# A change to a kernel

A Trainium2 kernel in raw Bass. Each change is traced through the code before it is run; then its result is given, and at the end why.

## The inputs

From the reference program:

~~~python
D_MODEL = 1024
BATCH = 1
SEQ = 512
DEPTH = 1
CHUNK = 64
DN_HEADS = 8
DN_HEAD_DIM = 128
DN_WIDTH = DN_HEADS * DN_HEAD_DIM
CONV_WIDTH = 4
AT_HEADS = 8
AT_HEAD_DIM = 64
AT_WIDTH = AT_HEADS * AT_HEAD_DIM
LEFT_CHUNKS = 8
BAND = LEFT_CHUNKS + 1
REL_CLIP = 256
N_EXPERTS = 64
TOP_K = 6
EXPERT_DIM = 256
SHARED_DIM = 256
ROUTED_SCALE = 2.5
MOE_BLOCK = 128
ALPHA = (2 * DEPTH) ** 0.25
BETA_INIT = (8 * DEPTH) ** -0.25
LN_EPS = 1e-5
RMS_EPS = 1e-6
L2_EPS = 1e-6
NEG_INF = -1e30
_IN_SPLITS = (DN_WIDTH, DN_WIDTH, DN_WIDTH, DN_WIDTH, DN_HEADS, DN_HEADS,
              AT_WIDTH, AT_WIDTH, AT_WIDTH, D_MODEL, D_MODEL)
IN_COLS = sum(_IN_SPLITS)
SPLIT_POINTS = tuple(int(v) for v in np.cumsum(_IN_SPLITS)[:-1])
kernel_name = "hybrid_deltanet_chunkattn_moe_deepnorm"
_drawn_inputs = setup_inputs
def setup_inputs(seed: int = 0) -> dict:
    key = jax.random.key(seed)
    ks = jax.random.split(key, 24)
    L, D = DEPTH, D_MODEL
    nrm = jax.random.normal
    dt = jnp.exp(jax.random.uniform(ks[4], (L, DN_HEADS)) * (math.log(0.1) - math.log(0.001))
                 + math.log(0.001))
    return {
        'x': nrm(ks[0], (BATCH, SEQ, D), jnp.float32),
        'w_in': nrm(ks[1], (L, D, IN_COLS), jnp.float32) * D ** -0.5,
        'conv_w': nrm(ks[2], (L, CONV_WIDTH, 3 * DN_WIDTH), jnp.float32) * CONV_WIDTH ** -0.5,
        'a_log': jnp.log(jax.random.uniform(ks[3], (L, DN_HEADS), jnp.float32, 1.0, 16.0)),
        'dt_bias': dt + jnp.log(-jnp.expm1(-dt)),
        'dn_norm_w': 1.0 + 0.02 * nrm(ks[5], (L, DN_HEAD_DIM), jnp.float32),
        'rel_table': 0.5 * nrm(ks[6], (L, AT_HEADS, 2 * REL_CLIP + 1), jnp.float32),
        'w_branch_a': nrm(ks[7], (L, DN_WIDTH, D), jnp.float32) * DN_WIDTH ** -0.5,
        'w_branch_b': nrm(ks[8], (L, AT_WIDTH, D), jnp.float32) * AT_WIDTH ** -0.5,
        'w_out': nrm(ks[9], (L, D, D), jnp.float32) * D ** -0.5 * BETA_INIT,
        'ln1_g': 1.0 + 0.02 * nrm(ks[10], (L, D), jnp.float32),
        'ln1_b': 0.02 * nrm(ks[11], (L, D), jnp.float32),
        'router_w': nrm(ks[12], (L, D, N_EXPERTS), jnp.float32) * D ** -0.5,
        'router_bias': 0.01 * nrm(ks[13], (L, N_EXPERTS), jnp.float32),
        'expert_w_gate_up': nrm(ks[14], (L, N_EXPERTS, D, 2 * EXPERT_DIM), jnp.float32) * D ** -0.5,
        'expert_w_down': nrm(ks[15], (L, N_EXPERTS, EXPERT_DIM, D), jnp.float32)
                         * EXPERT_DIM ** -0.5 * BETA_INIT,
        'shared_w_gate_up': nrm(ks[16], (L, D, 2 * SHARED_DIM), jnp.float32) * D ** -0.5,
        'shared_w_down': nrm(ks[17], (L, SHARED_DIM, D), jnp.float32) * SHARED_DIM ** -0.5 * BETA_INIT,
        'ln2_g': 1.0 + 0.02 * nrm(ks[18], (L, D), jnp.float32),
        'ln2_b': 0.02 * nrm(ks[19], (L, D), jnp.float32),
    }
def setup_inputs(seed=0):
    import zlib
    import numpy as np
    out = dict(_drawn_inputs(seed))
    spreads = {}
    factors = {'dn_norm_w': 2.776, 'ln2_g': 2.908, 'ln2_b': 2.842}
    for name, (base, spread) in spreads.items():
        noise = np.random.default_rng([zlib.crc32(name.encode()), seed]).standard_normal(out[name].shape)
        drawn = base * np.exp(spread * noise) if base else spread * noise
        out[name] = __import__('jax').numpy.asarray(drawn.astype(out[name].dtype))
    for name, factor in factors.items():
        out[name] = (out[name] * factor).astype(out[name].dtype)
    return out
~~~

## The kernel

This version passes the check below. Parts that the changes do not touch are left out, as marked.

~~~python
from contextlib import ExitStack
import concourse.bass as bass
from concourse import mybir
F32 = mybir.dt.float32
BF16 = mybir.dt.bfloat16
I32 = mybir.dt.int32
ALU = mybir.AluOpType
ACT = mybir.ActivationFunctionType
AX = mybir.AxisListType
P = 128
D = 1024
SEQ = 512
KC = D // P
TT = SEQ // P
HEADS = 8
CONV = 4
LEVELS = 7
# ... lines 18 to 22 left out
NE = 64
TOPK = 6
ED = 256
BLK = 64
NBLK = SEQ // BLK
MAXOVER = SEQ * TOPK // BLK
GROUP = 4
LISTS = NE + MAXOVER + GROUP
OOB = float(1 << 20)
ROUTED_SCALE = 2.5
ALPHA = 2.0 ** 0.25
# ... lines 34 to 45 left out
class Memory:
    def __init__(self, nc, ctx):
        self.nc, self.ctx, self.allocated = nc, ctx, []
    def sb(self, name, shape, dt=F32):
        return self.ctx.enter_context(self.nc.sbuf_tensor(name, shape, dt))
    def sem(self, name):
        self.allocated.append(self.nc.alloc_semaphore(name))
        return self.allocated[-1]
    def sems(self, name, n):
        return [self.sem(f"{name}{i}") for i in range(n)]
def run_phase(nc, phase, *args):
    with ExitStack() as ctx:
        mem = Memory(nc, ctx)
# ... lines 59 to 61 left out
def setup_phase(nc, mem, T, ps, x, w_in, conv_w, a_log, dt_bias, dn_norm_w):
    zero_done = mem.sem("zero_done")
    const_ready = mem.sem("const_ready")
    pool_step = mem.sem("pool_step")
    x_in = mem.sem("x_in")
    small_in = mem.sem("small_in")
    ba_in = mem.sem("ba_in")
    xT_psum = mem.sem("xT_psum")
    xT_copied = mem.sem("xT_copied")
    ba_psum = mem.sem("ba_psum")
    ba_copied = mem.sem("ba_copied")
    cum_psum = mem.sem("cum_psum")
    gates_act = mem.sem("gates_act")
    gates_dve = mem.sem("gates_dve")
    gates_ready = mem.sem("gates_ready")
    cw_psum = mem.sem("cw_psum")
    cw_ready = mem.sem("cw_ready")
    ident, upper, ones = T["ident"], T["upper"], T["ones"]
    xs, xT, GT = T["x"], T["xT"], T["GT"]
# ... lines 81 to 85 left out
    with nc.Block() as block:
        @block.sync
        def _(sp):
            for t in range(TT):
                sp.dma_start(xs[:, t, :], x[0, t * P:(t + 1) * P, :]).then_inc(x_in, 16)
# ... lines 91 to 93 left out
        def _(pool):
            steps = 0
            nc.gpsimd.memset(ones[:, :], 1.0).then_inc(pool_step, 1)
            nc.gpsimd.memset(ident[:, :], 0.0).then_inc(pool_step, 1)
# ... lines 98 to 106 left out
            for l in range(LEVELS):
                b = 1 << l
                half = masks[:, l, :].rearrange("p (m r) -> p m r", r=2 * b)[:, :, b:2 * b]
                pool.wait_ge(pool_step, steps)
                nc.gpsimd.memset(half, 1.0).then_inc(pool_step, 1)
# ... lines 112 to 121 left out
        def _(pe):
# ... lines 123 to 131 left out
            nc.tensor.transpose(ps[7][:, 0:96], cw_rows[:, :], ident[0:96, 0:96]).then_inc(cw_psum, 1)
# ... lines 133 to 141 left out
            nc.tensor.matmul(ps[6][:, 0:32], ones[:, :], gw[:, 4, :], start=True, stop=True).then_inc(cum_psum, 1)
        @block.scalar
        def _(act):
# ... lines 145 to 148 left out
            for c in range(0, KC, 2):
                act.wait_ge(xT_psum, c + 1)
                nc.scalar.copy(xT[:, c, :], ps[c % 4][:, :]).then_inc(xT_copied, 1)
# ... lines 152 to 169 left out
        def _(dve):
            for c in range(1, KC, 2):
                dve.wait_ge(xT_psum, c + 1)
                dve.wait_ge(xT_copied, c)
                nc.vector.tensor_copy(xT[:, c, :], ps[c % 4][:, :]).then_inc(xT_copied, 1)
# ... lines 175 to 183 left out
            nc.vector.tensor_tensor(v(1), a_in, row(0), ALU.add).then_inc(gates_dve, 1)
# ... lines 185 to 188 left out
            nc.vector.tensor_scalar(gw[:, 3, :], gw[:, 3, :], 1.0, None, ALU.add).then_inc(gates_dve, 1)
            dve.wait_ge(gates_act, 4)
            nc.vector.scalar_tensor_tensor(out=gw[:, 2, :], in0=gw[:, 1, :], scalar=0.0, in1=gw[:, 5, :],
                                           op0=ALU.max, op1=ALU.add).then_inc(gates_dve, 1)
# ... lines 193 to 195 left out
            nc.vector.tensor_scalar(gw[:, 0, :], gw[:, 0, :], 1.0, None, ALU.add).then_inc(gates_dve, 1)
# ... lines 197 to 208 left out
def delta_phase(nc, mem, T, ps, w_in):
    S = mem.sem
# ... lines 211 to 243 left out
    y_ready = mem.sems("y_ready", LEVELS)
# ... lines 245 to 259 left out
    ident, upper, ones, masks = T["ident"], T["upper"], T["ones"], T["masks"]
    xT, GT, cw, dnT, eps = T["xT"], T["GT"], T["cw"], T["dnT"], T["eps"]
# ... lines 262 to 297 left out
    with nc.Block() as block:
# ... lines 299 to 310 left out
        def _(pe):
# ... lines 312 to 325 left out
            def body(h, fillers):
# ... lines 327 to 347 left out
                nc.tensor.matmul(ps[5][:, :], ones[:, :], ug[:, :, :], start=True, stop=True).then_inc(gcrow_psum, 1)
# ... lines 349 to 375 left out
                for l in range(1, LEVELS):
# ... lines 377 to 383 left out
                    pe.wait_ge(y_ready[l], now)
# ... lines 385 to 402 left out
                for n in range(TT):
                    at = slice(n * P, (n + 1) * P)
# ... lines 405 to 455 left out
        def _(act):
# ... lines 457 to 466 left out
            def body(h, last):
# ... lines 468 to 488 left out
                for l in range(1, LEVELS):
                    act.wait_ge(y_psum[l], now)
                    nc.scalar.copy(Y[:, :, :], tiles(ps[7])).then_inc(y_ready[l], 1)
# ... lines 492 to 511 left out
        def _(dve):
            def tap(g, k, head1):
# ... lines 514 to 520 left out
                else:
                    nc.vector.scalar_tensor_tensor(out=ch[:, g, k:SEQ], in0=ps[g % 2][:, 0:SEQ - k], scalar=w,
                                                   in1=ch[:, g, k:SEQ], op0=ALU.mult, op1=ALU.add).then_inc(tap_done[g][k], 1)
# ... lines 524 to 530 left out
            def body(h, last):
# ... lines 532 to 565 left out
                nc.vector.tensor_tensor(XT[:, :, :], all_tiles(ident[:, :]), LO[:, 0, :, :], ALU.subtract).then_inc(xt_ready[0], 1)
# ... lines 567 to 580 left out
                for n in range(TT):
                    if n < TT - 1:
# ... lines 583 to 585 left out
                        else:
                            dve.wait_ge(s_ready[n - 1], now)
                            nc.vector.scalar_tensor_tensor(out=St[:, n % 2, :], in0=St[:, (n - 1) % 2, :],
                                                           scalar=hc[:, 4, n:n + 1], in1=ps[6][:, 0:P],
                                                           op0=ALU.mult, op1=ALU.add).then_inc(s_ready[n], 1)
# ... lines 591 to 602 left out
def attention_phase(nc, mem, T, ps, w_in, rel_table, rel_scratch):
    S = mem.sem
# ... lines 605 to 626 left out
    ident, xT, aoT = T["ident"], T["xT"], T["aoT"]
# ... lines 628 to 641 left out
    with nc.Block() as block:
# ... lines 643 to 662 left out
        def _(pool):
# ... lines 664 to 670 left out
            with pool.Fori(1, PAIRS) as j:
                pool.wait_ge(sc_ready[1][TT - 1], j)
                nc.gpsimd.tensor_copy(bias_pair[:, :, :], bias[:, bass.ds(2 * j, 2), :]).then_inc(bp_ready, 1)
                pool.wait_ge(ao_psum[1], j)
                nc.gpsimd.tensor_copy(avh[:, :, :], av[:, :, bass.ds(j * P, P)]).then_inc(avh_ready, 1)
# ... lines 676 to 738 left out
        def _(act):
# ... lines 740 to 742 left out
            def body(j):
# ... lines 744 to 757 left out
                for e in range(2):
                    for kt in range(TT):
                        i = e * TT + kt
                        act.wait_ge(pt_psum[e][kt], now)
                        nc.scalar.copy(PT[:, i % 2, kt * P:SEQ], ps[4 + i % 2][:, kt * P:SEQ]).then_inc(pt_ready[e][kt], 1)
# ... lines 763 to 767 left out
        def _(dve):
# ... lines 769 to 775 left out
            def body(j):
                now = j + 1
                dve.wait_ge(bp_ready, now)
                for e in range(2):
                    for n in range(TT):
# ... lines 781 to 783 left out
                        nc.vector.tensor_tensor(sc[:, e, n, 0:L], ps[2 + n % 2][:, 0:L], bias_pair[:, e, 0:L][:, ::-1],
                                                ALU.add).then_inc(sc_ready[e][n], 1)
# ... lines 786 to 799 left out
def merge_phase(nc, mem, T, ps, w_in, w_a, w_b, w_out, ln_g, ln_b, x1_rows):
# ... lines 801 to 805 left out
    wo_in, ln_in = mem.sem("wo_in"), mem.sem("ln_in")
# ... lines 807 to 809 left out
        mem.sems(n, TT) for n in ("st_done", "ag_done", "ln_ln", "ln_rs", "ln_n", "ln_m", "ln_done"))
    x1_out = T["x1_out"]
    x1t_psum, x1t_ready = mem.sem("x1t_psum"), mem.sem("x1t_ready")
    xs, xT, dnT, aoT, ident, eps = T["x"], T["xT"], T["dnT"], T["aoT"], T["ident"], T["eps"]
# ... lines 814 to 822 left out
    HALF = D // 2
    with nc.Block() as block:
        @block.sync
        def _(sp):
            def load(p, k, start):
                src, at, n = sources[k]
# ... lines 829 to 842 left out
            for t in range(TT):
                sp.wait_ge(ln_done[t], 1)
                sp.dma_start(x1_rows[t * P:(t + 1) * P, :], xs[:, t, :]).then_inc(x1_out, 16)
# ... lines 846 to 879 left out
        def _(act):
# ... lines 881 to 898 left out
            for c in range(KC):
                act.wait_ge(x1t_psum, c + 1)
                nc.scalar.copy(xT[:, c, :], ps[c % 4][:, :]).then_inc(x1t_ready, 1)
        @block.gpsimd
        def _(pool):
            pool.wait_ge(ln_in, 32)
            for t in range(TT):
                pool.wait_ge(ln_m[t], 1)
                nc.gpsimd.tensor_tensor(xs[:, t, :], xs[:, t, :], b_row[:, :], ALU.add).then_inc(ln_done[t], 1)
        @block.vector
        def _(dve):
            def body(i):
                for p in range(2):
# ... lines 912 to 917 left out
                    nc.vector.tensor_tensor(mT[:, 2 * i + p, :], sg[:, p, 0, :], sg[:, p, 1, :], ALU.add).then_inc(merged[p], 1)
            with dve.Fori(0, KC // 2) as i:
                body(i)
            for t in range(TT):
                dve.wait_ge(mix_psum[t], 1)
                for half in range(2):
                    at = slice(half * HALF, (half + 1) * HALF)
                    nc.vector.scalar_tensor_tensor(out=xs[:, t, at], in0=xs[:, t, at], scalar=ALPHA, in1=ps[2 * t + half][:, :],
                                                   op0=ALU.mult, op1=ALU.add).then_inc(z_done[t], 1)
                for half in range(2):
                    dve.wait_ge(z_done[t], half + 1)
                    nc.vector.bn_stats(stats[:, t, half, :], xs[:, t, half * HALF:(half + 1) * HALF]).then_inc(st_done[t], 1)
# ... lines 930 to 937 left out
                nc.vector.tensor_tensor(xs[:, t, :], xs[:, t, :], g_row[:, :], ALU.mult).then_inc(ln_m[t], 1)
def route_phase(nc, mem, T, ps, router_w, router_bias, ws_gu, ws_down):
    S = mem.sem
# ... lines 941 to 945 left out
    vals_ready = S("vals_ready")
    ov_ready, ov_psum, ov_rows = S("ov_ready"), S("ov_psum"), S("ov_rows")
    sel_ready = mem.sems("sel_ready", 2)
# ... lines 949 to 964 stand in the diff
    topi = mem.sb("topi", [P, TT, 8], mybir.dt.uint32)
    topf = mem.sb("topf", [P, TT, 8])
    hot = mem.sb("hot", [P, TOPK, TT, NE])
    M = mem.sb("M", [P, TT, NE])
# ... lines 969 to 974 left out
    slot = mem.sb("slot", [P, NBLK + 1, BLK])
# ... lines 976 to 980 left out
    hit = mem.sb("hit", [P, NE, NBLK])
    groups = mem.sb("groups", [P, MAXOVER // GROUP + 1])
    ov = mem.sb("ov", [P, 8])
# ... lines 984 to 991 stand in the diff
    over_from = T["over_from"]
    tile_no = mem.sb("tile_no", [P, TT])
# ... lines 994 to 1000 stand in the diff
        @block.sync
        def _(sp):
            sp.dma_start(wr[:, :, :], router_w.rearrange("(c p) n -> p c n", p=P)).then_inc(r_in, 16)
            sp.dma_start(brow[:, :], router_bias.partition_broadcast(P)).then_inc(r_in, 16)
            sp.dma_start(wg[:, :, :], ws_gu.rearrange("(c p) n -> p c n", p=P)).then_inc(s_in, 16)
            sp.dma_start(wd[:, :, :], ws_down.rearrange("(c p) n -> p c n", p=P)).then_inc(s_in, 16)
# ... lines 1007 to 1010 left out
        def _(pool):
# ... lines 1012 to 1019 left out
            nc.gpsimd.tensor_tensor(strict[:, :], upper[:, :], ident[:, :], ALU.subtract).then_inc(gs, 1)
# ... lines 1021 to 1025 left out
        def _(pe):
# ... lines 1027 to 1033 left out
            for g in range(4):
                for c in range(KC):
                    mm = nc.tensor.matmul(ps[2 + g][:, :], wg[:, c, g * P:(g + 1) * P], xT[:, c, :],
# ... lines 1037 to 1040 left out
            for t in range(TT):
                for u in range(t):
                    nc.tensor.matmul(ps[0][:, t * NE:(t + 1) * NE], ones[:, :], M[:, u, :], start=(u == 0), stop=False)
                nc.tensor.matmul(ps[0][:, t * NE:(t + 1) * NE], strict[:, :], M[:, t, :], start=(t == 0), stop=True)
            for u in range(TT):
# ... lines 1046 to 1060 stand in the diff
            pe.wait_ge(vals_ready, 1)
# ... lines 1062 to 1072 stand in the diff
            with pe.Fori(0, turns) as i:
                for k in range(GROUP):
                    q = k % 2
                    e = pe.value_load(blk_e[0:1, bass.ds(GROUP * i + (NE + k), 1)], min_val=0, max_val=NE - 1)
                    pe.wait_ge(sel_ready[q], 2 * i + (BATCHES + k // 2 + 1))
                    for t in range(TT):
# ... lines 1079 to 1087 stand in the diff
            act.wait_ge(lg_psum, 1)
            nc.scalar.activation(score[:, :, :], ps[0][:, 0:TT * NE].rearrange("p (t n) -> p t n", n=NE),
                                 ACT.Sigmoid).then_inc(sc_done, 1)
            for k in range(2):
                act.wait_ge(sg_psum[k], 1)
                nc.scalar.activation(hT[:, k, :], ps[2 + k][:, :], ACT.Silu).then_inc(sg_act[k], 1)
        @block.vector
        def _(dve):
            step = [0]
            def then(instruction):
                step[0] += 1
                instruction.then_inc(rt, 1)
                dve.wait_ge(rt, step[0])
            dve.wait_ge(sc_done, 1)
            dve.wait_ge(r_in, 32)
            then(nc.vector.tensor_tensor(biased[:, :, :], score[:, :, :], by_expert(brow[:, :]), ALU.add))
            for t in range(TT):
                last = nc.vector.max(top[:, t, :], biased[:, t, :])
            then(last)
            for t in range(TT):
                last = nc.vector.max_index(topi[:, t, :], top[:, t, :], biased[:, t, :])
            then(last)
            then(nc.vector.tensor_copy(topf[:, :, :], topi[:, :, :]))
            dve.wait_ge(gs, 9)
# ... lines 1112 to 1119 stand in the diff
            then(nc.vector.tensor_tensor(M[:, :, :], hot[:, 0, :, :], hot[:, 1, :, :], ALU.add))
            for k in range(2, TOPK):
                last = nc.vector.tensor_tensor(M[:, :, :], M[:, :, :], hot[:, k, :, :], ALU.add)
                if k < TOPK - 1:
                    then(last)
            last.then_inc(m_ready, 1)
            flat = lambda a: a.rearrange("p t n -> p (t n)")
            then(nc.vector.scalar_tensor_tensor(out=flat(kidx[:, :, :]), in0=flat(hot[:, 2, :, :]), scalar=2.0,
                                                in1=flat(hot[:, 1, :, :]), op0=ALU.mult, op1=ALU.add))
            for k in range(3, TOPK):
                then(nc.vector.scalar_tensor_tensor(out=flat(kidx[:, :, :]), in0=flat(hot[:, k, :, :]), scalar=float(k),
                                                    in1=flat(kidx[:, :, :]), op0=ALU.mult, op1=ALU.add))
# ... lines 1132 to 1146 left out
            nc.vector.tensor_copy(vals[:, :, :, 6], rest[:, :, :]).then_inc(vals_ready, 1)
# ... lines 1148 to 1163 left out
            then(nc.vector.tensor_reduce(ov[:, 0:1], line(over[:, :, :]), AX.X, ALU.add))
            then(nc.vector.tensor_tensor(over[:, :, :], hit[:, :, :], b_of[:, :, :], ALU.mult))
            then(nc.vector.tensor_reduce(ov[:, 2:3], line(over[:, :, :]), AX.X, ALU.add))
            then(nc.vector.tensor_reduce(ov[:, 3:4], line(hit[:, :, :]), AX.X, ALU.add))
            then(nc.vector.tensor_scalar(ov[:, 3:4], ov[:, 3:4], -float(NBLK), float(NBLK), ALU.mult, ALU.add))
            nc.vector.tensor_tensor(ov[:, 1:2], ov[:, 2:3], ov[:, 3:4], ALU.add).then_inc(ov_ready, 1)
            then(nc.vector.tensor_scalar(groups[:, :], groups[:, :], incl[:, NE - 1, NBLK - 1:NBLK], None, ALU.is_le))
            then(nc.vector.tensor_reduce(ov[:, 4:5], groups[:, :], AX.X, ALU.add))
            then(nc.vector.tensor_copy(trips[:, :], ov[0:1, 4:5]))
            nc.vector.memset(over_from[:, 0:1], 0)
            then(nc.vector.tensor_copy(over_from[:, 1:NE + 1], incl[0:1, :, NBLK - 1]))
# ... lines 1175 to 1189 stand in the diff
            nc.vector.tensor_copy(blk_b[:, :], ps[3][0:1, P:2 * P]).then_inc(ov_rows, 1)
            def first_blocks(i, q):
                shape = [P, TT, AT_ONCE, BLK]
                where = posm[:, :, bass.ds(2 * AT_ONCE * i + AT_ONCE * q, AT_ONCE)]
                nc.vector.tensor_tensor(sel[:, q, :, :, :], slot[:, 0:1, :].unsqueeze(1).broadcast_to(shape),
# ... lines 1195 to 1197 left out
            with dve.Fori(1, BATCHES) as i:
# ... lines 1199 to 1203 left out
            def later(i, k):
                e = dve.value_load(blk_e[0:1, bass.ds(GROUP * i + (NE + k), 1)], min_val=0, max_val=NE - 1)
                b = dve.value_load(blk_b[0:1, bass.ds(GROUP * i + k, 1)], min_val=0, max_val=NBLK)
                nc.vector.tensor_tensor(sel[:, k % 2, :, 0, :], slot[:, bass.ds(b, 1), :].broadcast_to([P, TT, BLK]),
                                        posm[:, :, bass.ds(e, 1)].broadcast_to([P, TT, BLK]),
                                        ALU.is_equal).then_inc(sel_ready[k % 2], 1)
            with dve.Fori(0, turns) as i:
                for k in range(GROUP):
                    dve.wait_ge(sel_used[k % 2], 2 * i + (BATCHES + k // 2))
                    later(i, k)
# ... lines 1214 to 1224 stand in the diff
            then(nc.vector.tensor_scalar(work[:, 1, :], col(3), -OOB, OOB, ALU.mult, ALU.add))
            then(nc.vector.tensor_scalar(work[:, 2, :], col(2), 2.0, place[:, 2:3], ALU.mult, ALU.add))
            then(nc.vector.scalar_tensor_tensor(out=work[:, 2, :], in0=work[:, 0, :], scalar=2.0 * TOPK,
                                                in1=work[:, 2, :], op0=ALU.mult, op1=ALU.add))
            for a in range(2):
                part, every = slice(a * BLK, (a + 1) * BLK), bass.ds(a, NE // 2, 2)
                nc.vector.tensor_tensor(T["tok_idx"][part, :], work[part, 0, every], work[part, 1, every], ALU.add)
            nc.vector.tensor_tensor(T["tok_over"][:, :], work[:, 0, NE:LISTS], work[:, 1, NE:LISTS], ALU.add)
            nc.vector.tensor_tensor(T["row_idx"][:, :], work[:, 2, :], work[:, 1, :], ALU.add)
            then(nc.vector.tensor_tensor(T["slot_w"][:, :], col(4), col(5), ALU.add))
            nc.vector.tensor_tensor(T["slot_w"][:, :], T["slot_w"][:, :], col(6), ALU.add)
def experts_phase(nc, mem, T, ps, x1_rows, y_rows):
    PAIRS = GROUP // 2
    TURNS = NE // GROUP
# ... lines 1239 to 1250 left out
    y_ready = mem.sems("ey_ready", GROUP)
    col2_ready = mem.sems("col2_ready", GROUP)
    scattered = mem.sems("scattered", GROUP)
    blank = mem.sem("blank")
    first_over_col, over_col = mem.sem("first_over_col"), mem.sem("over_col")
    over_gathered = mem.sem("over_gathered")
    over_xt_psum, over_xt_ready = mem.sem("over_xt_psum"), mem.sem("over_xt_ready")
# ... lines 1258 to 1263 stand in the diff
    x1_out = T["x1_out"]
    xg = mem.sb("gathered_x", [P, PAIRS, D])
    xgT = mem.sb("gathered_xT", [P, PAIRS, KC, P])
    gate = mem.sb("gate", [P, 2, P])
    h = mem.sb("hidden", [P, 2, P])
    hT = mem.sb("hiddenT", [P, 2, P])
    y = mem.sb("expert_y", [P, GROUP, D // 2])
    col = mem.sb("tok_col", [P, PAIRS], I32)
    col2 = mem.sb("row_col", [P, GROUP], I32)
    xo = mem.sb("over_x", [BLK, D])
    xoT = mem.sb("over_xT", [P, KC, BLK])
    gate_o, h_o, hT_o = (mem.sb(n, [P, P]) for n in ("over_gate", "over_hidden", "over_hiddenT"))
# ... lines 1276 to 1281 stand in the diff
    def later_blocks(engine, i, s):
        return tuple(engine.value_load(over_from[0:1, bass.ds(GROUP * i + (s + k), 1)], min_val=0, max_val=MAXOVER)
                     for k in range(2))
    with nc.Block() as block:
        @block.sync
        def _(sp):
            with sp.Fori(1, TURNS) as i:
# ... lines 1289 to 1294 left out
        def _(pool):
            nc.gpsimd.memset(xg[:, :, :], 0.0).then_inc(blank, 1)
            nc.gpsimd.memset(xo[:, :], 0.0).then_inc(blank, 1)
            pool.wait_ge(x1_out, 16 * TT)
            pool.dma_start(yo[:, :], x1_rows[0:P, 0:D // 2]).then_inc(over_free, 16)
            pool.wait_ge(blank, 2)
            last_token, last_row = pool.to_reg(SEQ - 1), pool.to_reg(2 * SEQ * TOPK - 1)
            def gather(i, q, first=False):
# ... lines 1303 to 1306 left out
                nc.gpsimd.tensor_copy(col[:, q:q + 1], tok_idx[:, bass.ds(PAIRS * i + q, 1)]).then_inc(copied, 1)
                pool.wait_ge(x1_out, 16 * TT)
                pool.wait_ge(copied, 1 if first else i)
# ... lines 1310 to 1313 left out
            def scatter(i, s):
                k, now = block_at(i, s)
                pool.wait_ge(y_ready[k], now)
                nc.gpsimd.tensor_copy(col2[:, k:k + 1], row_idx[:, bass.ds(GROUP * i + s, 1)]).then_inc(col2_ready[k], 1)
# ... lines 1318 to 1323 left out
            def gather_later(j, now, first=False):
                copied = first_over_col if first else over_col
                nc.gpsimd.tensor_copy(col_o[:, :], tok_over[:, bass.ds(j, 1)]).then_inc(copied, 1)
                pool.wait_ge(x1_out, 16 * TT)
# ... lines 1328 to 1332 left out
            def later(i, s):
                start, end = later_blocks(pool, i, s)
                with pool.If(start < end):
                    with pool.Fori(start, end) as j:
# ... lines 1337 to 1339 left out
                        nc.gpsimd.tensor_copy(col2_o[:, :], row_idx[:, bass.ds(j + NE, 1)]).then_inc(over_col2, 1)
# ... lines 1341 to 1345 left out
            def turn(i, first=False, last=False):
                for s in range(GROUP):
                    later(i, s)
                    if not (first and s == 0):
                        scatter(i, s - 1)
                    if s % 2 == 0 and not last:
                        gather(i + 1, s // 2)
# ... lines 1353 to 1360 left out
            for k in range(GROUP):
                pool.wait_ge(scattered[k], 16 * TURNS)
# ... lines 1363 to 1366 left out
        def _(pe):
# ... lines 1368 to 1376 left out
            def gate_up_products(bank, x, k, part):
                for c in range(KC):
                    halves = wgu[:, k, c, :].rearrange("p (g a n) -> p a g n", g=2, a=2)
# ... lines 1380 to 1389 left out
            def later(i, s):
                start, end = later_blocks(pe, i, s)
                with pe.If(start < end):
                    with pe.Fori(start, end) as j:
# ... lines 1394 to 1402 left out
                        gate_up_products(shared, xoT, s, slice(0, BLK)).then_inc(over_gu_psum, 1)
                        pe.wait_ge(over_h, j + 1)
                        nc.tensor.transpose(shared[:, 0:P], h_o[:, :], ident[:, :]).then_inc(over_h_psum, 1)
                        pe.wait_ge(over_ht, j + 1)
                        down_products(shared, hT_o, s).then_inc(over_y_psum, 1)
            def gate_up(i, s, first=False):
# ... lines 1409 to 1413 left out
                if not first:
# ... lines 1415 to 1417 left out
            def hidden(i, s, first=False):
                k, now = block_at(i, s)
                pe.wait_ge(h_ready[k], now)
                nc.tensor.transpose(ps[4][:, k % 2 * P:k % 2 * P + P], h[:, k % 2, :], ident[:, :]).then_inc(h_psum[k], 1)
            def down(i, s, first=False):
                k, now = block_at(i, s)
                pe.wait_ge(dn_in[k], 16 * now)
                pe.wait_ge(ht_ready[k], now)
                if not first:
# ... lines 1427 to 1435 stand in the diff
                        transposes(i + q // PAIRS, q % PAIRS, s % 2)
# ... lines 1437 to 1445 stand in the diff
            down(TURNS - 1, GROUP - 1)
        @block.scalar
        def _(act):
            def later(i, s):
                start, end = later_blocks(act, i, s)
                with act.If(start < end):
                    with act.Fori(start, end) as j:
# ... lines 1453 to 1459 left out
            def turn(i, first=False, unused=False):
                for s in range(GROUP):
                    later(i, s)
                    k, now = block_at(i, s)
                    act.wait_ge(gu_psum[k], now)
                    nc.scalar.activation(gate[:, k % 2, :], ps[k % 2][:, 0:P], ACT.Silu).then_inc(gate_ready[k], 1)
                    if not (first and s == 0):
                        b, then_ = block_at(i, s - 1)
                        act.wait_ge(y_psum[b], then_)
                        if not (first or unused and s == 0):
                            act.wait_ge(scattered[b], 16 * (then_ - 1))
                        nc.scalar.copy(y[:, b, :], ps[6 + b % 2][:, :]).then_inc(y_ready[b], 1)
                    act.wait_ge(h_psum[k], now)
                    nc.scalar.copy(hT[:, k % 2, :], ps[4][:, k % 2 * P:k % 2 * P + P]).then_inc(ht_ready[k], 1)
# ... lines 1474 to 1480 left out
            nc.scalar.copy(y[:, b, :], ps[6 + b % 2][:, :]).then_inc(y_ready[b], 1)
        @block.vector
        def _(dve):
# ... lines 1484 to 1487 left out
            def weighted(out, silu, up, number):
                return nc.vector.scalar_tensor_tensor(out=out, in0=silu, scalar=slot_w[:, bass.ds(number, 1)], in1=up,
                                                      op0=ALU.mult, op1=ALU.mult)
            def later(i, s):
                start, end = later_blocks(dve, i, s)
                with dve.If(start < end):
                    with dve.Fori(start, end) as j:
                        dve.wait_ge(over_xt_psum, j + 1)
                        nc.vector.tensor_copy(xoT[:, :, :], shared[:, :].rearrange("p (c n) -> p c n", n=BLK)) \
# ... lines 1497 to 1503 stand in the diff
                    dve.wait_ge(gate_ready[k], now)
                    weighted(h[:, k % 2, :], gate[:, k % 2, :], ps[k % 2][:, P:2 * P], GROUP * i + s).then_inc(h_ready[k], 1)
# ... lines 1506 to 1514 stand in the diff
    y_in, s_done, pair_done, s2_done = (mem.sems(n, TT) for n in ("y_in", "s_done", "pair_done", "s2_done"))
    ln_in = mem.sem("fln_in")
    st_done, ag_done, ln_ln, ln_rs, ln_n, ln_m, ln_done, out_done = (
        mem.sems(n, TT) for n in ("fst", "fag", "fll", "frs", "fln", "flm", "fld", "out_done"))
    xs, eps = T["x"], T["eps"]
    yt = mem.sb("choices", [P, TT, TOPK, D])
    g_row, b_row = mem.sb("ln2_g_row", [P, D]), mem.sb("ln2_b_row", [P, D])
# ... lines 1522 to 1524 left out
    with nc.Block() as block:
        @block.sync
        def _(sp):
            for t in range(TT):
                sp.dma_start(yt[:, t, :, :], rows[t]).then_inc(y_in[t], 16)
            for t in range(TT):
                sp.wait_ge(ln_done[t], 1)
                sp.dma_start(out[0, t * P:(t + 1) * P, :], xs[:, t, :]).then_inc(out_done[t], 16)
# ... lines 1533 to 1545 left out
        def _(pool):
            for t in range(TT):
                pool.wait_ge(y_in[t], 16)
                nc.gpsimd.tensor_tensor(yt[:, t, 4, :], yt[:, t, 4, :], yt[:, t, 5, :], ALU.add).then_inc(pair_done[t], 1)
            pool.wait_ge(ln_in, 32)
            for t in range(TT):
                pool.wait_ge(ln_m[t], 1)
                nc.gpsimd.tensor_tensor(xs[:, t, :], xs[:, t, :], b_row[:, :], ALU.add).then_inc(ln_done[t], 1)
        @block.vector
        def _(dve):
            HALF = D // 2
            for t in range(TT):
                dve.wait_ge(y_in[t], 16)
                for k in range(5):
# ... lines 1560 to 1563 left out
                    nc.vector.tensor_tensor(xs[:, t, :], xs[:, t, :], yt[:, t, k, :], ALU.add).then_inc(s_done[t], 1)
                dve.wait_ge(s_done[t], 5)
                for half in range(2):
                    nc.vector.bn_stats(stats[:, t, half, :], xs[:, t, half * HALF:(half + 1) * HALF]).then_inc(st_done[t], 1)
# ... lines 1568 to 1575 left out
                nc.vector.tensor_tensor(xs[:, t, :], xs[:, t, :], g_row[:, :], ALU.mult).then_inc(ln_m[t], 1)
def program(nc, x, w_in, conv_w, a_log, dt_bias, dn_norm_w, rel_table, w_branch_a, w_branch_b, w_out, ln1_g, ln1_b,
            router_w, router_bias, expert_w_gate_up, expert_w_down, shared_w_gate_up, shared_w_down, ln2_g, ln2_b,
            out):
    with ExitStack() as ctx:
        mem = Memory(nc, ctx)
        ps = [ctx.enter_context(nc.psum_tensor(f"bank{i}", [P, 512], F32)) for i in range(8)]
        branches = ctx.enter_context(ExitStack())
        front = Memory(nc, branches)
        T = {
            "ident": mem.sb("ident", [P, P]),
            "upper": mem.sb("upper", [P, P]),
            "ones": mem.sb("ones", [P, P]),
            "eps": mem.sb("eps", [P, 3]),
            "x": mem.sb("x_rows", [P, TT, D]),
            "xT": mem.sb("xT", [P, KC, SEQ]),
# ... lines 1592 to 1604 left out
        rel_scratch = nc.dram_tensor("rel_scratch", [AHEADS, SEQ + P], F32, kind="Internal").ap()
        x1_rows = nc.dram_tensor("x1_rows", [SEQ, D], F32, kind="Internal").ap()
# ... lines 1607 to 1609 left out
        T["x1_out"] = mem.sem("x1_out")
        run_phase(nc, merge_phase, T, ps, w_in, w_branch_a[0], w_branch_b[0], w_out[0], ln1_g[0:1, :], ln1_b[0:1, :],
                  x1_rows)
        branches.close()
        expert_buffers = ctx.enter_context(ExitStack())
# ... lines 1615 to 1620 stand in the diff
        T["row_idx"] = experts.sb("row_idx", [P, LISTS], I32)
        T["slot_w"] = experts.sb("slot_w", [P, LISTS])
        T["gu_in"], T["dn_in"] = mem.sems("gu_in", GROUP), mem.sems("dn_in", GROUP)
        def load_gu(sp, s, e, free=None):
            part = expert_w_gate_up[0][bass.ds(e, 1)].rearrange("e (c p) n -> p (e c) n", p=P)
# ... lines 1626 to 1628 left out
        def load_down(sp, s, e, free=None):
            part = expert_w_down[0][bass.ds(e, 1)].rearrange("e (c p) n -> p (e c) n", p=P)
# ... lines 1631 to 1661 left out
~~~

## The check

Each version is built for the chip and then run in the instruction-level simulator with its race detector on. The run must end, and the outputs must be finite and agree with the reference within bounds. A version can fail by a data race, a semaphore race, a deadlock, NaN or inf, wrong values, a read of memory that it has not written, or a refusal by the build. The simulator fills memory that was never written with NaN and refuses most reads of bytes that still belong to an earlier tile.

## Change 1, to the kernel above

~~~diff
--- before.py
+++ after.py
@@ -949,16 +949,11 @@
     sel_used = mem.sems("sel_used", 2)
     sg_psum = mem.sems("sg_psum", 4)
     sg_act = mem.sems("sg_act", 2)
-    sh_ready = mem.sems("sh_ready", 2)
-    sd_psum = mem.sems("sd_psum", TT)
-    sd_done = mem.sems("sd_done", TT)
-    x1_out = T["x1_out"]
-    xs, xT, ident, upper, ones = T["x"], T["xT"], T["ident"], T["upper"], T["ones"]
+    xT, ident, upper, ones = T["xT"], T["ident"], T["upper"], T["ones"]
     wr = mem.sb("wr", [P, KC, NE])
     brow = mem.sb("brow", [P, NE])
     wg = mem.sb("ws_gu", [P, KC, 2 * ED])
-    wd = mem.sb("ws_down", [P, ED // P, D])
-    hT = mem.sb("shared_hT", [P, 2, SEQ])
+    wd, hT = T["ws_down"], T["shared_hT"]
     score = mem.sb("score", [P, TT, NE])
     biased = mem.sb("biased", [P, TT, NE])
     top = mem.sb("top", [P, TT, 8])
@@ -984,8 +979,10 @@
     posm, vals, cnt = mem.sb("posm", [P, TT, NE]), mem.sb("vals", [P, TT, NE, 8], BF16), mem.sb("cnt", [P, NE])
     listed = mem.sb("listed", [P, LISTS, 8])
     work = mem.sb("list_work", [P, 3, LISTS])
-    low = mem.sb("low", [BLK, LISTS, 8])
-    twice = mem.sb("twice", [BLK, P])
+    low = mem.sb("low", [P, NE // 2, 8])
+    low_later = mem.sb("low_later", [BLK, LISTS - NE, 8])
+    twice = mem.sb("twice", [P, P])
+    halves = [slice(0, BLK), slice(BLK, P)]
     half_listed, listed_psum = S("half_listed"), S("listed_psum")
     blk_b = mem.sb("blk_b", [1, P], I32)
     blk_e, trips = mem.sb("blk_e", [1, LISTS], I32), mem.sb("trips", [1, 1], I32)
@@ -994,7 +991,6 @@
     AT_ONCE = 4
     BATCHES = NE // (2 * AT_ONCE)
     sel = mem.sb("sel", [P, 2, TT, AT_ONCE, BLK], BF16)
-    HALF = D // 2
     by_expert = lambda a: a.unsqueeze(1).broadcast_to([P, TT, NE])
     by_tile = lambda a: a.unsqueeze(2).broadcast_to([P, TT, NE])
     with nc.Block() as block:
@@ -1046,15 +1042,6 @@
                 mm = nc.tensor.matmul(ps[0][:, TT * NE:(TT + 1) * NE], ones[:, :], M[:, u, :], start=(u == 0),
                                       stop=(u == TT - 1))
             mm.then_inc(pos_psum, 1)
-            for t in range(TT):
-                for half in range(2):
-                    for k in range(2):
-                        pe.wait_ge(sh_ready[k], 1)
-                        if t > 0:
-                            pe.wait_ge(sd_done[t - 1], 1 + half)
-                        mm = nc.tensor.matmul(ps[6 + half][:, :], hT[:, k, t * P:(t + 1) * P],
-                                              wd[:, k, half * HALF:(half + 1) * HALF], start=(k == 0), stop=(k == 1))
-                    mm.then_inc(sd_psum[t], 1)
             pe.wait_ge(ov_ready, 1)
             nc.tensor.transpose(ps[3][0:1, 0:P], ov[:, 0:1], ident[:, :])
             nc.tensor.transpose(ps[3][0:1, P:2 * P], ov[:, 1:2], ident[:, :]).then_inc(ov_psum, 1)
@@ -1062,11 +1049,12 @@
             with pe.Fori(0, BATCHES) as i:
                 for q in range(2):
                     pe.wait_ge(sel_ready[q], i + 1)
-                    for m in range(AT_ONCE):
+                    for m in range(0, AT_ONCE, 2):
                         e = 2 * AT_ONCE * i + (AT_ONCE * q + m)
                         for t in range(TT):
-                            mm = nc.tensor.matmul(ps[1][0:BLK, bass.ds(8 * e, 8)], sel[:, q, t, m, :], vals[:, t, e, :],
-                                                  start=(t == 0), stop=(t == TT - 1))
+                            mm = nc.tensor.matmul(ps[1][:, bass.ds(8 * e, 16)],
+                                                  sel[:, q, t, m:m + 2, :].rearrange("p m c -> p (m c)"),
+                                                  vals[:, t, bass.ds(e, 2), :], start=(t == 0), stop=(t == TT - 1))
                     mm.then_inc(sel_used[q], 1)
             pe.wait_ge(ov_rows, 1)
             turns = pe.value_load(trips[0:1, 0:1], min_val=1, max_val=MAXOVER // GROUP + 1)
@@ -1079,9 +1067,11 @@
                         mm = nc.tensor.matmul(ps[2][0:BLK, bass.ds(8 * GROUP * i + 8 * k, 8)], sel[:, q, t, 0, :],
                                               vals[:, t, bass.ds(e, 1), :], start=(t == 0), stop=(t == TT - 1))
                     mm.then_inc(sel_used[q], 1)
-            pe.wait_ge(half_listed, 2)
-            nc.tensor.matmul(ps[4][:, :], twice[:, :], low[:, 0:NE, :], start=True, stop=True)
-            nc.tensor.matmul(ps[5][:, 0:8 * (LISTS - NE)], twice[:, :], low[:, NE:LISTS, :], start=True,
+            pe.wait_ge(half_listed, 3)
+            for a in range(2):
+                nc.tensor.matmul(ps[4 + a][:, 0:8 * NE // 2], twice[halves[a], :], low[halves[a], :, :],
+                                 start=True, stop=True)
+            nc.tensor.matmul(ps[2][:, 0:8 * (LISTS - NE)], twice[halves[0], :], low_later[:, :, :], start=True,
                              stop=True).then_inc(listed_psum, 1)
         @block.scalar
         def _(act):
@@ -1112,8 +1102,9 @@
             nc.vector.tensor_scalar(place[:, 1:2], place[:, 0:1], 1.0, None, ALU.add)
             nc.vector.tensor_scalar(place[:, 2:3], place[:, 0:1], float(BLK), None, ALU.is_ge)
             nc.vector.memset(ov[:, :], 0.0)
-            for h in range(2):
-                nc.vector.tensor_copy(twice[:, h * BLK:(h + 1) * BLK], ident[0:BLK, 0:BLK])
+            for a in range(2):
+                for b in range(2):
+                    nc.vector.tensor_copy(twice[halves[a], halves[b]], ident[halves[a], halves[a]])
             for k in range(TOPK):
                 last = nc.vector.tensor_tensor(hot[:, k, :, :], by_expert(iota_e[:, :]), by_tile(topf[:, :, k]), ALU.is_equal)
             then(last)
@@ -1175,15 +1166,7 @@
             for k in range(2):
                 dve.wait_ge(sg_act[k], 1)
                 dve.wait_ge(sg_psum[2 + k], 1)
-                nc.vector.tensor_tensor(hT[:, k, :], hT[:, k, :], ps[4 + k][:, :], ALU.mult).then_inc(sh_ready[k], 1)
-            for t in range(TT):
-                for half in range(2):
-                    at = slice(half * HALF, (half + 1) * HALF)
-                    dve.wait_ge(sd_psum[t], half + 1)
-                    if t == 0 and half == 0:
-                        dve.wait_ge(x1_out, 16 * TT)
-                    nc.vector.scalar_tensor_tensor(out=xs[:, t, at], in0=xs[:, t, at], scalar=ALPHA, in1=ps[6 + half][:, :],
-                                                   op0=ALU.mult, op1=ALU.add).then_inc(sd_done[t], 1)
+                then(nc.vector.tensor_tensor(hT[:, k, :], hT[:, k, :], ps[4 + k][:, :], ALU.mult))
             dve.wait_ge(ov_psum, 1)
             then(nc.vector.tensor_copy(blk_e[:, 0:NE], iota_e[0:1, :]))
             then(nc.vector.tensor_copy(blk_e[:, NE:LISTS], ps[3][0:1, 0:LISTS - NE]))
@@ -1214,11 +1197,14 @@
             for q in range(2):
                 dve.wait_ge(sel_used[q], 2 * turns + BATCHES)
             by_block = lambda bank, n: bank[:, 0:8 * n].rearrange("p (e v) -> p e v", v=8)
-            nc.vector.tensor_copy(low[:, 0:NE, :], by_block(ps[1][0:BLK, :], NE)).then_inc(half_listed, 1)
-            nc.vector.tensor_copy(low[:, NE:LISTS, :], by_block(ps[2][0:BLK, :], LISTS - NE)).then_inc(half_listed, 1)
+            for a in range(2):
+                nc.vector.tensor_copy(low[halves[a], :, :], by_block(ps[1], NE)[halves[a], bass.ds(a, NE // 2, 2), :]) \
+                    .then_inc(half_listed, 1)
+            nc.vector.tensor_copy(low_later[:, :, :], by_block(ps[2][0:BLK, :], LISTS - NE)).then_inc(half_listed, 1)
             dve.wait_ge(listed_psum, 1)
-            nc.vector.tensor_copy(listed[:, 0:NE, :], by_block(ps[4], NE))
-            then(nc.vector.tensor_copy(listed[:, NE:LISTS, :], by_block(ps[5], LISTS - NE)))
+            for a in range(2):
+                nc.vector.tensor_copy(listed[:, bass.ds(a, NE // 2, 2), :], by_block(ps[4 + a], NE // 2))
+            then(nc.vector.tensor_copy(listed[:, NE:LISTS, :], by_block(ps[2], LISTS - NE)))
             col = lambda k: listed[:, :, k]
             then(nc.vector.scalar_tensor_tensor(out=work[:, 0, :], in0=col(0), scalar=float(P), in1=col(1),
                                                 op0=ALU.mult, op1=ALU.add))
@@ -1258,6 +1244,7 @@
     over_gu_psum, over_gate, over_h = mem.sem("over_gu_psum"), mem.sem("over_gate"), mem.sem("over_h")
     over_h_psum, over_ht, over_y_psum = mem.sem("over_h_psum"), mem.sem("over_ht"), mem.sem("over_y_psum")
     over_y, over_col2 = mem.sem("over_y"), mem.sem("over_col2")
+    sd_psum, sd_done = mem.sem("sd_psum"), mem.sem("sd_done")
     over_free = mem.sem("over_free")
     ident, wgu, wdn = T["ident"], T["wgu"], T["wdn"]
     tok_idx, tok_over, row_idx, slot_w, over_from = (T[n] for n in ("tok_idx", "tok_over", "row_idx", "slot_w", "over_from"))
@@ -1276,6 +1263,8 @@
     yo = mem.sb("over_y", [P, D // 2])
     col_o, col2_o = mem.sb("over_tok_col", [P, 1], I32), mem.sb("over_row_col", [P, 1], I32)
     parts = [slice(0, BLK), slice(BLK, P)]
+    HALF = D // 2
+    xs = T["x"]
     shared = ps[5]
     def block_at(i, s):
         return s % GROUP, i + (s // GROUP + 1)
@@ -1427,9 +1416,22 @@
                     before, then_ = block_at(i, s - 2)
                     pe.wait_ge(y_ready[before], then_)
                 down_products(ps[6 + k % 2], hT[:, k % 2, :], k).then_inc(y_psum[k], 1)
+            def shared_down(t):
+                if t >= 2:
+                    pe.wait_ge(y_ready[t - 2], 1)
+                for half in range(2):
+                    if half:
+                        pe.wait_ge(sd_done, 2 * t + 1)
+                    for k in range(2):
+                        mm = nc.tensor.matmul(ps[6 + t % 2][:, :], T["shared_hT"][:, k, t * P:(t + 1) * P],
+                                              T["ws_down"][:, k, half * HALF:(half + 1) * HALF],
+                                              start=(k == 0), stop=(k == 1))
+                    mm.then_inc(sd_psum, 1)
             def turn(i, first=False, last=False):
                 for s in range(GROUP):
                     later(i, s)
+                    if first and s:
+                        pe.wait_ge(sd_done, 2 * s)
                     gate_up(i, s, first and s < 2)
                     if not (last and s >= GROUP - 2):
                         q = s // 2 + 1
@@ -1437,9 +1439,12 @@
                     if not (first and s == 0):
                         down(i, s - 1, first and s < 3)
                     hidden(i, s, first and s < 2)
+                    if first:
+                        shared_down(s)
             for a in range(2):
                 transposes(0, 0, a, True)
             turn(0, first=True)
+            pe.wait_ge(sd_done, 2 * TT)
             with pe.Fori(1, TURNS - 1) as i:
                 turn(i)
             turn(TURNS - 1, last=True)
@@ -1497,7 +1502,7 @@
                             .then_inc(over_xt_ready, 1)
                         dve.wait_ge(over_gate, j + 1)
                         weighted(h_o[:, :], gate_o[:, :], shared[:, P:2 * P], j + NE).then_inc(over_h, 1)
-            def turn(i, last=False):
+            def turn(i, first=False, last=False):
                 for s in range(GROUP):
                     later(i, s)
                     k, now = block_at(i, s)
@@ -1506,9 +1511,18 @@
                     if not (last and s >= GROUP - 2):
                         q = s // 2 + 1
                         copy_x(i + q // PAIRS, q % PAIRS, s % 2)
+                    if first:
+                        for half in range(2):
+                            at = slice(half * HALF, (half + 1) * HALF)
+                            dve.wait_ge(sd_psum, 2 * s + half + 1)
+                            nc.vector.scalar_tensor_tensor(out=xs[:, s, at], in0=xs[:, s, at], scalar=ALPHA,
+                                                           in1=ps[6 + s % 2][:, :], op0=ALU.mult,
+                                                           op1=ALU.add).then_inc(sd_done, 1)
             for a in range(2):
                 copy_x(0, 0, a)
-            with dve.Fori(0, TURNS - 1) as i:
+            dve.wait_ge(x1_out, 16 * TT)
+            turn(0, first=True)
+            with dve.Fori(1, TURNS - 1) as i:
                 turn(i)
             turn(TURNS - 1, last=True)
 def final_phase(nc, mem, T, ps, ln_g, ln_b, y_rows, out):
@@ -1615,6 +1629,8 @@
         experts = Memory(nc, expert_buffers)
         T["wgu"] = experts.sb("expert_gu", [P, GROUP, KC, 2 * ED])
         T["wdn"] = experts.sb("expert_down", [P, GROUP, ED // P, D])
+        T["ws_down"] = experts.sb("ws_down", [P, ED // P, D])
+        T["shared_hT"] = experts.sb("shared_hT", [P, ED // P, SEQ])
         T["over_from"] = experts.sb("over_from", [1, NE + 1], I32)
         T["tok_idx"] = experts.sb("tok_idx", [P, NE // 2], I32)
         T["tok_over"] = experts.sb("tok_over", [P, LISTS - NE], I32)
~~~

### Trace

1. Hunks in order.
- Route names: `sh_ready`, `sd_psum`, `sd_done`, `x1_out` and `xs` leave; `wd` and `hT` become `T["ws_down"]` and `T["shared_hT"]`.
- `low` becomes [128,32,8], `low_later` [64,52,8] and `twice` [128,128]. `HALF` leaves.
- PE route: the shared down product (banks 6 and 7, waits on `sh_ready` and `sd_done`) is removed before the `ov` transposes.
- PE selection: expert pairs, 128 output partitions and 16 columns of bank 1.
- PE doubling: `half_listed` 3, banks 4, 5 and 2.
- DVE route: `twice` gets four copies, the `hT` product goes through `then`, the residual is removed, and `low` and `listed` copies are split by half.
- Experts: new `sd_psum`, `sd_done`, `HALF`, `xs`, `shared_down` on PE (banks 6 and 7), residual on DVE, and turn 0 peeled on DVE.
- Program: two more buffers in `experts`.

2. Pair selection. `sel[:, q, t, m:m + 2, :]` is 2x64 contiguous bf16, so the stationary operand is [128,128]. The moving operand `vals[:, t, bass.ds(e, 2), :]` is [128,2,8], 16 columns. First trip: i=0, q=0, m=0 gives e=0, columns 0 to 15. Middle: i=3, q=1, m=2 gives e=30, columns 240 to 255. Last: i=7, q=1, m=2 gives e=62, columns 496 to 511, inside 512. Partitions 0-63 hold slots of e and 64-127 slots of e+1, and the useful parts are the two diagonal ones. Does `start=(t == 0)` spoil other pairs? It clears bits and not data (the Trainium skill, PSUM page), and groups follow one another, so finished sums stay.

3. Reading that back. `by_block(ps[1], NE)[halves[a], bass.ds(a, NE // 2, 2), :]` takes even experts from partitions 0-63 and odd ones from 64-127, exactly the diagonals, and shape [64,32,8] matches `low[halves[a], :, :]`. Source and destination start on the same partition.

4. Doubling. `twice[halves[a], halves[b]]` is an identity in each of four places. With K=64, `twice[halves[a], :]` sends `low` row p mod 64 to all 128 partitions; 256 columns fit each bank. The operands start at partitions 0 and 64, two different row tiles. Can they collide in one bank? They write banks 4, 5 and 2, all different. Bank 2 was read into `low_later` by DVE before this: increments are 2+1, and `pe.wait_ge(half_listed, 3)` needs all of them. `listed[:, bass.ds(a, NE // 2, 2), :]` interleaves 32+32 experts, then 52 later lists. Values are as before.

5. `sel_used` counts: one increment per q per batch remains, so the DVE wait `2 * turns + BATCHES` is met. `hT` through `then`: each product adds one to `rt` and waits for its own count. The listing shows no other reader of `rt`.

6. The removed PE block took waits with it, so each must be listed. `pe.wait_ge(sh_ready[k], 1)` for k=0 and 1 stood before the `ov` transposes. `sh_ready[k]` was incremented by the DVE product, after `dve.wait_ge(sg_act[k], 1)`. So PE knew that ACT had finished `nc.scalar.activation(hT[:, k, :], ps[2 + k][:, :], ACT.Silu)`, which reads banks 2 and 3. Which later PE writes touch those banks?

7. Bank 3: `nc.tensor.transpose(ps[3][0:1, 0:P], ov[:, 0:1], ident[:, :])` and its neighbour at columns 128 to 255. ACT's k=1 Silu reads all of bank 3, partition 0 included. The only wait now right before the transposes is `pe.wait_ge(ov_ready, 1)`. `ov_ready` is incremented on DVE by the add into `ov[:, 1:2]`, which stands before the loop with `dve.wait_ge(sg_act[k], 1)`. The printed DVE chain to that point comes from `sc_done`, `r_in`, `gs` and counts from `ps[0]`. `sc_done` is ACT's Sigmoid, issued before either Silu, so it says nothing about them. `sg_act[1]` reaches DVE only after `ov_ready` has gone out.

8. Does PE order itself? Its gate-up products for bank 3 precede the transposes, which orders write after write but not ACT's read between them. `pos_psum` and `m_ready` come from PE and from DVE before the `sg_act` waits. Lines 1037 to 1040 and 1148 to 1163 are left out; no printed line there waits on `sg_act`. So a write by PE and a read by ACT in bank 3, same bytes, have no order. In time the Silu would usually be done well before, but nothing enforces it; on the chip an overlap would also be a PSUM collision of one bank and quadrant.

9. Bank 2: overflow selection writes `ps[2][0:BLK, ...]` after `pe.wait_ge(ov_rows, 1)`. `ov_rows` follows the `hT` product, hence both `sg_act` waits. That one is ordered. Banks 4 and 5 are read by DVE before `half_listed`, also ordered.

10. Experts, PE turn 0. s=0: `shared_down(0)` writes bank 6, `sd_psum` 1, waits `sd_done` 1, second half, `sd_psum` 2. s=1: waits `sd_done` 2, so `down(0, 0)` may write bank 6; `shared_down(1)` uses bank 7. s=2: waits 4, `down(0, 1)` to bank 7, then `y_ready[0]` 1 before bank 6 is reused. s=3: waits 6, `down(0, 2)` to bank 6, then `y_ready[1]` 1 for bank 7. After the turn it waits 8 before turn 1 writes bank 7.

11. Could that lock? DVE at s does `h`, `copy_x`, then waits `sd_psum` 2s+1 and 2s+2. PE issues gate-up, transposes, down and hidden first, then the shared product, in the same order. ACT supplies `y_ready[0]` at its s=1 after `y_psum[0]`, and needs nothing of `sd_done`. No cycle.

12. Residual data. `dve.wait_ge(x1_out, 16 * TT)` precedes the first write of `xs`, so the row DMA has read it. Four tiles and two halves each scale `xs` once. `ws_down` is loaded in the route phase on `s_in`, shared with `wg`; the PE wait on it is in left-out lines, and `wg` needs the full 32 on a shared semaphore. The `dve.Fori(1, TURNS - 1)` start matches PE's. Space: two buffers of 8 KiB stay live in the expert phase; printed large buffers there come to roughly 185 KiB, below the 208 KiB.

13. Weighing. The selection, doubling and expert-phase schedules close. The removed `sh_ready` wait leaves ACT's Silu read of bank 3 unordered against the PE transposes, met in the route phase ahead of everything in the expert phase. A race detector that goes by ordering should report it; doubt remains over unseen lines. Forecast: a data race on bank 3.

Verdict before the run: it fails with a data race (chance of passing: 22 in 100).

### Result

The version failed with a data race.

~~~text
PsumBankConflict: PSUM bank conflict (core 0): PE WRITE(bank3) and the earlier Activation READ(bank3) both use PSUM bank 3, partitions 0-31, and nothing orders them: the earlier instruction is Activation instruction #444 and engine PE is only synchronized with Activation instructions through #442.
Prior Instruction I-2768 : ACT Activation wait:S[sg_psum1]>=1 out=[dt.float32@shared_hT_set+512:[[1024, 128], [1, 512]]] in=[dt.float32@bank3_set:[[512, 128], [1, 512]], 0, 1, 0] func=ActivationFunctionType.Silu  update:S[sg_act1]++1
Current Instruction I-2382 :  PE Matmult wait:S[ov_ready]>=1 out=[dt.float32@bank3_set:[[512, 1], [1, 128]]] in=[dt.float32@ident_set:[[128, 128], [1, 128]], dt.float32@ov_set:[[8, 128], [1, 1]]] start_tensor_calc=True stop_tensor_calc=True is_transpose=True tile_size=(128, 32) tile_position=(0, 0) 
~~~

## Trying a fix

Step 7 found this. I-2768, Activation #444, is the k=1 Silu reading bank 3. I-2382 is the first `ov` transpose, and its only printed wait is `ov_ready`; PE knows Activation through #442. The repair gives PE `sg_act[1]` directly before both transposes.

~~~diff
--- before.py
+++ after.py
@@ -1043,4 +1043,5 @@
                                       stop=(u == TT - 1))
             mm.then_inc(pos_psum, 1)
+            pe.wait_ge(sg_act[1], 1)
             pe.wait_ge(ov_ready, 1)
             nc.tensor.transpose(ps[3][0:1, 0:P], ov[:, 0:1], ident[:, :])
~~~

`sg_act[1]` rises once, when the k=1 Silu completes, so both transposes now follow the bank 3 read. That Silu needs only `sg_psum[1]`, from PE products issued earlier, so no cycle appears. Bank 2 is covered by `ov_rows`, banks 4 and 5 by `half_listed`. The pair selection and the new expert schedule have not been reached by the run; their counts close on recounting, yet left-out lines leave some risk. Chance of passing: 84 in 100.

The patched version passed the check.

The pass confirms the missing order, and the patch cures the fault. The patched version was not run on a chip. "That Silu needs only `sg_psum[1]`" is false: ACT first runs the Sigmoid on `lg_psum` and the k=0 Silu on `sg_psum[0]`. The run reached its end, so no cycle came of it. The transposes can no longer overlap the Silu. Moving them, with DVE's copies out of them, to a bank whose earlier accesses are all ordered before them would be another repair; bank 2 would not do as it stands, because the k=0 Silu reads it.

## Why change 1 failed

The rule comes from the message and from the Trainium skill's PSUM page: two engines on one bank and quadrant must be ordered. Before the change, `sh_ready[k]` carried that order from ACT through DVE's `hT` product to PE. That page reports `PSUM_COLLISION` and mostly wrong data for colliding readers. A chip is exposed whenever the two overlap or swap; not run.

The trace in hindsight. The forecast was right. Steps 6 and 7 decided it.

Step 12 is false in "two buffers of 8 KiB": `ws_down` is 2 x 1024 x 4 = 8 KiB per partition, but `shared_hT` is 2 x 512 x 4 = 4 KiB. Its 185 KiB total was an estimate.

Step 4's "row p mod 64" holds for a=0 only: for a=1 the row of `low` is 64 + p mod 64. Step 6 lists only the `sh_ready` waits of the removed block; its `sd_done[t - 1]` waits left too. They guarded the reuse of banks 6 and 7, which no printed line of the route phase now writes.

Step 11 says that ACT "needs nothing of `sd_done`". That holds for ACT's own waits only: `y_psum[0]` comes from PE's `down(0, 0)`, which follows PE's wait for `sd_done` 2. DVE raises that count without needing `y_ready[0]`, so there is still no cycle.

Steps 7 and 8 rested partly on left-out lines, as did step 12's `s_in` wait; the message settles that none of those lines orders the pair. The pass of the patched version settles, for the simulator, the doubts over selection, doubling and the expert turns.

To carry over. When a block of work moves out of an engine's stream, list every wait that leaves with it, and for each later PSUM access on that engine find what now orders it against other engines' reads and writes in the same bank and quadrant.
